# A change to a kernel

A Trainium2 kernel in Tile. Each change is traced through the code before it is run; then its result is given, and at the end why.

## The inputs

From the reference program:

~~~python
D_MODEL = 1024
BATCH = 1
SEQ = 512
DEPTH = 2
GLA_HEADS = 4
GLA_DK = D_MODEL // 2 // GLA_HEADS
GLA_DV = D_MODEL // GLA_HEADS
GLA_GATE_RANK = 16
GLA_TAU = 16.0
GLA_CHUNK = 64
NSA_HEADS = 16
NSA_GROUPS = 4
NSA_HPG = NSA_HEADS // NSA_GROUPS
NSA_HEAD_DIM = D_MODEL // NSA_HEADS
CMP_BLOCK = 32
CMP_STRIDE = 16
CMP_HIDDEN = 256
SLC_BLOCK = 64
SLC_TOP_N = 16
WINDOW = 512
Q_BLOCK = 128
ROPE_THETA = 500000.0
ROT_DIM = NSA_HEAD_DIM // 4
N_EXPERTS = 16
N_EXPERT_GROUPS = 4
EXPERTS_PER_GROUP = N_EXPERTS // N_EXPERT_GROUPS
TOP_K = 2
D_FF_EXPERT = D_MODEL // 4
DN_ALPHA = (2 * DEPTH) ** 0.25
DN_BETA = (8 * DEPTH) ** -0.25
LN_EPS = 1e-5
NEG = -1e30
BIG = 1e30
N_GLA_LAYERS = (DEPTH + 1) // 2
N_NSA_LAYERS = DEPTH // 2
GLA_IN = 2 * GLA_HEADS * GLA_DK + 2 * GLA_HEADS * GLA_DV + GLA_GATE_RANK
NSA_IN = NSA_HEADS * NSA_HEAD_DIM + 6 * NSA_GROUPS * NSA_HEAD_DIM + 3 * NSA_HEADS
kernel_name = 'hybrid_gla_nsa_moe_deepnorm'
_drawn_inputs = setup_inputs
def setup_inputs(seed: int = 0) -> dict:
    key = jax.random.key(seed)
    ks = jax.random.split(key, 20)
    f32 = jnp.float32
    def nrm(k, shape, scale):
        return jax.random.normal(k, shape, f32) * scale
    D = D_MODEL
    nG, nN = N_GLA_LAYERS, N_NSA_LAYERS
    cmp_in = CMP_BLOCK * NSA_HEAD_DIM
    return {
        'x': nrm(ks[0], (BATCH, SEQ, D), 1.0),
        'gla_w_in': nrm(ks[1], (nG, D, GLA_IN), D ** -0.5),
        'gla_w_gate_up': nrm(ks[2], (nG, GLA_GATE_RANK, GLA_HEADS * GLA_DK), GLA_GATE_RANK ** -0.5),
        'gla_b_gate': nrm(ks[3], (nG, GLA_HEADS * GLA_DK), 0.1),
        'gla_norm_g': 1.0 + nrm(ks[4], (nG, GLA_DV), 0.02),
        'gla_w_out': nrm(ks[5], (nG, GLA_HEADS * GLA_DV, D), DN_BETA * (GLA_HEADS * GLA_DV) ** -0.5),
        'nsa_w_in': nrm(ks[6], (nN, D, NSA_IN), D ** -0.5),
        'nsa_w_cmp_k1': nrm(ks[7], (nN, cmp_in, CMP_HIDDEN), cmp_in ** -0.5),
        'nsa_w_cmp_k2': nrm(ks[8], (nN, CMP_HIDDEN, NSA_HEAD_DIM), CMP_HIDDEN ** -0.5),
        'nsa_w_cmp_v1': nrm(ks[9], (nN, cmp_in, CMP_HIDDEN), cmp_in ** -0.5),
        'nsa_w_cmp_v2': nrm(ks[10], (nN, CMP_HIDDEN, NSA_HEAD_DIM), CMP_HIDDEN ** -0.5),
        'nsa_cmp_pe': nrm(ks[11], (nN, CMP_BLOCK, NSA_HEAD_DIM), 0.1),
        'nsa_w_out': nrm(ks[12], (nN, NSA_HEADS * NSA_HEAD_DIM, D), DN_BETA * (NSA_HEADS * NSA_HEAD_DIM) ** -0.5),
        'moe_w_router': nrm(ks[13], (D, N_EXPERTS), D ** -0.5),
        'moe_b_router': nrm(ks[14], (N_EXPERTS,), 0.01),
        'moe_w_gate': nrm(ks[15], (DEPTH, N_EXPERTS, D, D_FF_EXPERT), D ** -0.5),
        'moe_w_up': nrm(ks[16], (DEPTH, N_EXPERTS, D, D_FF_EXPERT), D ** -0.5),
        'moe_w_down': nrm(ks[17], (DEPTH, N_EXPERTS, D_FF_EXPERT, D), DN_BETA * D_FF_EXPERT ** -0.5),
        'ln_g': 1.0 + nrm(ks[18], (DEPTH, 2, D), 0.02),
        'ln_b': nrm(ks[19], (DEPTH, 2, D), 0.02),
    }
def setup_inputs(seed=0):
    import zlib
    import numpy as np
    out = dict(_drawn_inputs(seed))
    spreads = {}
    factors = {'gla_norm_g': 4.232, 'nsa_cmp_pe': 5.331}
    for name, (base, spread) in spreads.items():
        noise = np.random.default_rng([zlib.crc32(name.encode()), seed]).standard_normal(out[name].shape)
        drawn = base * np.exp(spread * noise) if base else spread * noise
        out[name] = __import__('jax').numpy.asarray(drawn.astype(out[name].dtype))
    for name, factor in factors.items():
        out[name] = (out[name] * factor).astype(out[name].dtype)
    return out
~~~

## The kernel

This version passes the check below. Parts that the changes do not touch are left out, as marked.

~~~python
import math
from contextlib import ExitStack, contextmanager
import concourse.bass as bass
import concourse.tile as tile
from concourse import mybir
from concourse._compat import with_exitstack
from concourse.masks import make_identity
F32 = mybir.dt.float32
F16 = mybir.dt.float16
BF16 = mybir.dt.bfloat16
I32 = mybir.dt.int32
U8 = mybir.dt.uint8
AF = mybir.ActivationFunctionType
OP = mybir.AluOpType
AX = mybir.AxisListType
P = 128
D = 1024
KT = 8
NT = 4
S = 512
WS = 64.0
IWS = 1.0 / WS
ALPHA = 4 ** 0.25
EPS = 1e-5
NE = 16
CAP = 96
# ... lines 27 to 33 stand in the diff
NHL = 4
HS = 16.0
NEG = -1e30
class Trunk:
    def __init__(self, ctx, tc, a, out):
        self.ctx, self.tc, self.nc, self.a, self.out = ctx, tc, tc.nc, a, out
        pool = lambda name, bufs, **kw: ctx.enter_context(tc.tile_pool(name=name, bufs=bufs, **kw))
        self.cst = pool("cst", 1)
        self.wp = pool("wp", 1)
        self.xp = pool("xp", 1)
        self.ps = pool("ps", 8, space=bass.MemoryType.PSUM)
        self.dr = pool("dr", 1, space=bass.MemoryType.DRAM)
        self.ph, self.big, self.na2 = None, None, 0
        self.wx, self.nwx, self.unit = None, 0, 0
        self.queue = []
        self.consts()
    @contextmanager
    def phase(self, name, na2=0):
        old = self.ph, self.big, self.na2
        with self.tc.tile_pool(name=name, bufs=1, reuse_waits="tile") as p:
            self.ph = p
            if na2:
                self.big, self.na2 = p, na2
            yield
        self.ph, self.big, self.na2 = old
    def later(self, *fns):
        self.queue.extend(fns)
    def pump(self, n=None):
        n = len(self.queue) if n is None else min(n, len(self.queue))
        for _ in range(n):
            self.queue.pop(0)()
    def drain(self):
        while self.queue:
            self.pump()
    def const(self, shape, dt, name):
        return self.cst.tile(shape, dt, name=name, tag=name)
    def bank(self, dt=F32):
        return self.ps.tile([P, 512] if dt == F32 else [P, 1024], dt, name="bank", tag="bank")
    def xtile(self, name):
        return self.xp.tile([P, D], F32, name=name, tag="x", bufs=5)
    def A2(self, name="A2"):
        return self.big.tile([P, D], F32, name=name, tag="A2", bufs=self.na2)
    def xt_tile(self, name="xt"):
        return self.xp.tile([P, 2, KT, P], F16, name=name, tag="T", bufs=5)
    def tmp(self, shape, dt, tag, bufs=2):
        return self.ph.tile(shape, dt, name=tag, tag=tag, bufs=bufs)
# ... lines 80 to 93 left out
    def bcast(self, name, row, n, pool=None, tag=None):
        t = (pool or self.cst).tile([P, n], F32, name=tag or name, tag=tag or name)
        self.nc.sync.dma_start(t, bass.AP(tensor=row.tensor, offset=row.offset, ap=[[0, P], [1, n]]))
        return t
    def ln_params(self, i):
        r = []
        for n in ("lng", "lnb"):
            row = self.a[n][i:i + 1]
            t = self.ph.tile([P, D], F32, name=n, tag="ln", bufs=2)
# ... lines 103 to 122 stand in the diff
        hl = self.const([P, 2, n], F16, name)
        nc.scalar.activation(hl[:, 0], src, AF.Copy, scale=scale)
        nc.vector.scalar_tensor_tensor(hl[:, 1], src, scale, hl[:, 0], op0=OP.mult, op1=OP.subtract)
        return hl
    def hilo(self, hi, lo, src):
        self.nc.scalar.activation(hi, src, AF.Copy)
        self.nc.vector.tensor_sub(lo, src, hi)
# ... lines 130 to 138 left out
        ps = self.bank()
# ... lines 140 to 145 left out
    def proj_moving(self, out, w, xt):
        nc = self.nc
        for k in range(KT):
            s = slice(k * 256, (k + 1) * 256)
            nc.tensor.matmul(out, xt[0][:, k], w[0][:, s], start=(k == 0), stop=False)
            nc.tensor.matmul(out, xt[0][:, k], w[1][:, s], start=False, stop=False)
            nc.tensor.matmul(out, xt[1][:, k], w[0][:, s], start=False, stop=(k == KT - 1))
    def load_x(self):
        nc, a = self.nc, self.a
        xT = [self.ph.tile([P, KT, S], F16, name=f"xT{i}", tag="xT", bufs=2) for i in range(2)]
        for k in range(0, KT, 2):
            st = self.wp.tile([P, 2048], F32, name="wst", tag="wst", bufs=NST)
# ... lines 158 to 166 left out
    def transpose_split(self, src, name):
        nc = self.nc
        xt = self.xt_tile(name)
        for half in range(2):
            ps = self.bank()
            for j in range(4):
                k = half * 4 + j
                nc.tensor.transpose(ps[:, j * P:(j + 1) * P], src[:, k * P:(k + 1) * P], self.identf)
            v = ps.rearrange("p (k t) -> p k t", k=4)
            self.hilo(xt[:, 0, half * 4:half * 4 + 4], xt[:, 1, half * 4:half * 4 + 4], v)
        return [xt[:, 0], xt[:, 1]]
    def rsqrt(self, v, n, name):
        nc = self.nc
        t = self.tmp([P, 3, n], F32, "rsq" + name, 2)
        y, u = t[:, 0], t[:, 1]
        nc.vector.tensor_scalar(u.bitcast(I32), v.bitcast(I32), 1, None, op0=OP.logical_shift_right)
        nc.vector.tensor_scalar(y.bitcast(I32), u.bitcast(I32), -1.0, float(0x5F3759DF), op0=OP.mult, op1=OP.add)
        for _ in range(3):
            nc.vector.scalar_tensor_tensor(u, y, -0.5, y, op0=OP.mult, op1=OP.mult)
# ... lines 186 to 224 stand in the diff
        xt = self.xT[t] = self.transpose_split(self.x[t], f"xt{t}")
        o = self.bank()[:, :NE]
        for k in range(KT):
            s = slice(k * NE, (k + 1) * NE)
# ... lines 229 to 235 stand in the diff
        W = a["gla_in"]
        wl = self.split_small(sm["gl"], KT * 16, "wl")
        wgu = self.const([16, 512], F32, "wgu")
        nc.sync.dma_start(wgu, a["gla_gu"])
        ps = self.bank()
        for k in range(KT):
            s = slice(k * 16, (k + 1) * 16)
            nc.tensor.matmul(ps[:16], wl[:, 0, s], xT[0][:, k, :], start=(k == 0), stop=False)
            nc.tensor.matmul(ps[:16], wl[:, 0, s], xT[1][:, k, :], start=False, stop=False)
            nc.tensor.matmul(ps[:16], wl[:, 1, s], xT[0][:, k, :], start=False, stop=(k == KT - 1))
# ... lines 246 to 287 left out
        q2, k2T, dec, PT = [None] * 4, [None] * 4, [], [None] * 4
# ... lines 289 to 363 left out
    def gla_out(self, q2, k2T, dec, PT, v, gr):
        nc = self.nc
        st = [None] * 4
        def heads(p):
# ... lines 368 to 371 left out
            for h in range(4):
                hs = slice(h * 256, (h + 1) * 256)
# ... lines 374 to 395 left out
            for h in range(4):
                hs = slice(h * 256, (h + 1) * 256)
# ... lines 398 to 411 left out
    def moe_consts(self):
        nc = self.nc
        ws = self.small["wr"]
# ... lines 415 to 430 left out
        self.before = self.const([P, P], F16, "before")
        nc.vector.tensor_scalar(self.before, jp, 0.0, None, op0=OP.is_gt)
        self.yslots = self.dr.tile([SLOTS, D], F32, name="yslots")
# ... lines 434 to 436 left out
    def route(self):
        nc = self.nc
        T = lambda shape, name, dt=F32: self.tmp(shape, dt, "rt_" + name, 1)
        V = nc.vector
        s = self.rs
        V.tensor_scalar(s, s, 0.5, 0.5, op0=OP.mult, op1=OP.add)
# ... lines 443 to 453 left out
        V.tensor_tensor(t2, t2, t3, op=OP.max)
# ... lines 455 to 469 left out
        V.tensor_scalar(pen, ing1, 1.0, 1e30, op0=OP.subtract, op1=OP.mult)
# ... lines 471 to 474 left out
        oh = T([P, 2, NT, NE], "oh")
# ... lines 476 to 478 left out
        o16 = T([P, NT, NE], "o16", F16)
        V.tensor_add(o16, oh[:, 0], oh[:, 1])
        pp = self.bank()
        for t in range(NT):
            for u in range(t + 1):
                nc.tensor.matmul(pp[:, t * NE:(t + 1) * NE], self.before if u == t else self.ones, o16[:, u],
                                 start=(u == 0), stop=(u == t))
        pc = pp[:, NT * NE:(NT + 1) * NE]
        for u in range(NT):
            nc.tensor.matmul(pc, self.ones, o16[:, u], start=(u == 0), stop=(u == NT - 1))
# ... lines 489 to 495 stand in the diff
        o2 = oh.rearrange("p c t e -> p c (t e)")
        V.tensor_mul(pr, o2, ov.rearrange("p t e -> p (t e)")[:, None, :].to_broadcast([P, 2, NT * NE]))
        sl = self.tmp([P, 2 * NT], F32, "rt_sl", 1)
        V.tensor_reduce(sl, pr.rearrange("p c (t e) -> p (c t) e", e=NE), axis=AX.X, op=OP.add)
        gi = self.tmp([P, 2 * NT], I32, "rt_gi", 2)
        V.tensor_scalar(gi, sl, float(SLOTS - 1), None, op0=OP.min)
        cm = self.tmp([P, 1], F32, "rt_cm", 1)
        V.tensor_reduce(cm, pc, axis=AX.X, op=OP.max)
        ci = self.tmp([P, 1], I32, "rt_ci", 2)
        V.tensor_copy(ci, cm)
        V.tensor_mul(pr, o2, s.rearrange("p t e -> p (t e)")[:, None, :].to_broadcast([P, 2, NT * NE]))
        gw = self.tmp([P, 2, NT], F32, "rt_gw", 2)
        V.tensor_reduce(gw.rearrange("p c t -> p (c t)"), pr.rearrange("p c (t e) -> p (c t) e", e=NE),
                        axis=AX.X, op=OP.add)
        sm = T([P, NT], "sm")
        V.tensor_add(sm, gw[:, 0], gw[:, 1])
        V.reciprocal(sm, sm)
        V.tensor_mul(gw, gw, sm[:, None, :].to_broadcast([P, 2, NT]))
        V.tensor_scalar(gw, gw, 1.0 / ALPHA, None, op0=OP.mult)
        gm = self.tmp([P, NT, NE], F32, "rt_gm", 2)
        V.tensor_mul(gm, oh[:, 0], gw[:, 0][:, :, None].to_broadcast([P, NT, NE]))
# ... lines 517 to 535 stand in the diff
            oh = self.tmp([P, NT, CAP], F16, "ohe", 3)
            for t in range(NT):
                nc.gpsimd.tensor_scalar(oh[:, t], self.icap, px[:, t, e:e + 1], None, op0=OP.is_equal)
            xh = self.tmp([P, 2, KT, CAP], F16, "xh", 2)
            for half in range(2):
                ps = self.bank()
                for j in range(4):
                    k = half * 4 + j
                    o = ps[:, j * CAP:(j + 1) * CAP]
                    for t in range(NT):
                        for i in range(2):
                            nc.tensor.matmul(o, xs[t][:, i, k * P:(k + 1) * P], oh[:, t], start=(t == 0 and i == 0),
# ... lines 548 to 560 stand in the diff
                    o = hp[:, (2 * i + fb) * CAP:(2 * i + fb + 1) * CAP]
                    for k in range(KT):
                        s = slice(k * 256 + fb * P, k * 256 + fb * P + P)
                        nc.tensor.matmul(o, w[0][:, s], xh[:, 0, k], start=(k == 0), stop=False)
                        nc.tensor.matmul(o, w[1][:, s], xh[:, 0, k], start=False, stop=False)
                        nc.tensor.matmul(o, w[0][:, s], xh[:, 1, k], start=False, stop=(k == KT - 1))
            sg = self.tmp([P, 2 * CAP], F32, "sg", 2)
            nc.scalar.activation(sg, hp[:, :2 * CAP], AF.Silu, scale=IWS)
            h = self.tmp([P, 2 * CAP], F32, "h", 2)
            nc.vector.scalar_tensor_tensor(h, hp[:, 2 * CAP:4 * CAP], HS * IWS, sg, op0=OP.mult, op1=OP.mult)
            hh = self.tmp([P, 2, 2, CAP], F16, "hh", 2)
            h3 = h.rearrange("p (f c) -> p f c", f=2)
# ... lines 573 to 578 stand in the diff
                for fb in range(2):
                    s = slice(fb * D + n * 512, fb * D + n * 512 + 512)
# ... lines 581 to 620 stand in the diff
                    ps = []
                    for w in (wg, wu):
                        b = self.bank()
                        for t in range(NT):
                            o = b[:, t * P:(t + 1) * P]
                            for k in range(KT):
                                s = slice(k * 256 + fb * P, k * 256 + fb * P + P)
                                nc.tensor.matmul(o, w[0][:, s], xT[t][0][:, k], start=(k == 0), stop=False)
                                nc.tensor.matmul(o, w[1][:, s], xT[t][0][:, k], start=False, stop=False)
                                nc.tensor.matmul(o, w[0][:, s], xT[t][1][:, k], start=False, stop=(k == KT - 1))
                        ps.append(b)
                    sg = self.A2("dsg")
                    nc.scalar.activation(sg[:, :S], ps[0], AF.Silu, scale=IWS)
                    nc.vector.scalar_tensor_tensor(sg[:, S:], ps[1], HS * IWS, sg[:, :S], op0=OP.mult, op1=OP.mult)
                    self.hilo(hh[:, 0, fb], hh[:, 1, fb], sg[:, S:])
                for t in range(NT):
                    ts = slice(t * P, (t + 1) * P)
                    for n in range(2):
                        py = self.bank()
                        for fb in range(2):
                            s = slice(fb * D + n * 512, fb * D + n * 512 + 512)
# ... lines 642 to 648 stand in the diff
        T = lambda shape, name, dt=BF16: self.tmp(shape, dt, name, 1)
        self.identb = T([P, P], "identb")
        nc.vector.tensor_copy(self.identb, self.identf)
# ... lines 652 to 677 left out
        nc.vector.tensor_add(x2, x2, w)
    def k_layout(self, kt, kf):
        nc = self.nc
# ... lines 681 to 700 stand in the diff
        rc = sm["rc"].rearrange("p (t d) -> p t d", t=NT)
        rs = sm["rs"].rearrange("p (t d) -> p t d", t=NT)
        ngw = self.split_small(sm["ng"], KT * 48, "ngs")
        kcA, kcB, vc = PT([P, P], "kcA"), PT([P, P], "kcB"), PT([P, 129], "vc")
        kA = [PT([P, 4, S], f"kA{b}") for b in range(2)]
        kB = [PT([P, 4, S], f"kB{b}") for b in range(2)]
        V = [[PT([P, 4, 129], f"V{b}{t}") for t in range(NT)] for b in range(2)]
        qA = [PT([P, NT, 4, P], f"qA{g}") for g in range(4)]
        qB = [PT([P, NT, S], f"qB{g}") for g in range(4)]
        gate = PT([P, NT, 16, 3], "gate", F32)
        PE = lambda shape, name, dt=F16: self.ph.tile(shape, dt, name=name, tag="pe", bufs=5)
        pl = {k: PE([P, 2, 8, 130], "pl" + k) for k in "kv"}
        flat = lambda v: v.rearrange("p j h d -> p (j h d)")
        def gates():
            gb = self.bank()
            for t in range(NT):
                o = gb[:, t * 48:(t + 1) * 48]
                for k in range(KT):
                    s = slice(k * 48, (k + 1) * 48)
                    nc.tensor.matmul(o, xt[t][0][:, k], ngw[:, 0, s], start=(k == 0), stop=False)
                    nc.tensor.matmul(o, xt[t][0][:, k], ngw[:, 1, s], start=False, stop=False)
                    nc.tensor.matmul(o, xt[t][1][:, k], ngw[:, 0, s], start=False, stop=(k == KT - 1))
            g1 = gate.rearrange("p t h b -> p (t h b)")
            nc.scalar.activation(g1, gb[:, :NT * 48], AF.Tanh, scale=0.5 * IWS)
            nc.vector.tensor_scalar(g1, g1, 0.5, 0.5, op0=OP.mult, op1=OP.add)
        def evac_c(kind):
            def evac(tp, ps):
                cf = PE([P, 8, 2, 64], "cf", F32)
                src = ps.rearrange("p j h d -> p (j h) d")
                nc.scalar.activation(cf[:, :, 0], src, AF.Copy, scale=IWS)
                nc.scalar.activation(cf[:, :, 1], src, AF.Copy, scale=IWS)
                def post(j):
                    pt = self.bank()
                    for g in range(4):
                        nc.tensor.transpose(pt[:, g * P:(g + 1) * P], cf[:, j * 4 + g].rearrange("p a d -> p (a d)"),
                                            self.identf)
                    t = tp * 2 + j
                    for par in range(2):
                        r = slice(par * 64, par * 64 + 64)
                        sv = pt[r].rearrange("p (g c o e) -> p g c o e", g=4, o=8, e=2)[:, :, :, :, par]
                        dv = lambda i: pl[kind][r, i, :, 0:128].rearrange(
                            "p o (g c) -> p g c o", g=4)[:, :, t * 8:t * 8 + 8]
                        for g in range(4):
                            nc.scalar.copy(dv(0)[:, g], sv[:, g])
                            nc.vector.tensor_sub(dv(1)[:, g], sv[:, g], dv(0)[:, g])
# ... lines 746 to 748 left out
        def compress(kind, b, w):
            p = pl[kind]
            if b == 0:
                pe = sm["pe"].rearrange("p (s o) -> p o s", s=2)
                nc.scalar.copy(p[:, 0, :, 128:130], pe)
                nc.vector.tensor_sub(p[:, 1, :, 128:130], pe, p[:, 0, :, 128:130])
                hm[kind] = T([P, 2, 2, P], "hm" + kind), self.split_small(sm["w2" + kind], 128, "w2" + kind)
            h, w2 = hm[kind]
            o = self.bank()[:, :129]
            for j in range(16):
                ws = slice(j * P, (j + 1) * P)
                rhs = [p[:, i, j % 8, j // 8:j // 8 + 129] for i in range(2)]
                nc.tensor.matmul(o, w[0][:, ws], rhs[0], start=(j == 0), stop=False)
                nc.tensor.matmul(o, w[0][:, ws], rhs[1], start=False, stop=False)
                nc.tensor.matmul(o, w[1][:, ws], rhs[0], start=False, stop=(j == 15))
            bias = T([P, 1], "cb", F32, 2)
            nc.vector.tensor_scalar(bias, o[:, 128:129], IWS, None, op0=OP.mult)
            hx = T([P, 2, P], "hx", F32, 2)
            nc.vector.tensor_scalar(hx[:, 0], o[:, 0:128], IWS, bias, op0=OP.mult, op1=OP.add)
            nc.scalar.activation(hx[:, 1], hx[:, 0], AF.Tanh, scale=0.5)
            nc.vector.scalar_tensor_tensor(hx[:, 0], hx[:, 1], 1.0, hx[:, 0], op0=OP.add, op1=OP.mult)
            self.hilo(h[:, b, 0], h[:, b, 1], hx[:, 0])
            if b == 1:
                self.later(lambda: compress2(kind))
        def compress2(kind):
            h, w2 = hm[kind]
            po = self.bank()[:, :64]
            for b in range(2):
                ws = slice(b * 64, (b + 1) * 64)
# ... lines 778 to 792 left out
            def post():
                pt = self.bank(F16)
                nc.tensor.transpose(pt[:, 0:128], kt[:, 0:128], self.ident)
# ... lines 796 to 801 stand in the diff
            def evac(tp, ps):
                kf = T([P, 2, 4, 64], "kf", F32, 2)
                nc.scalar.activation(flat(kf), flat(ps), AF.Copy, scale=IWS)
                self.rope(kf, bc(rc, tp), bc(rs, tp), [P, 2, 4, 8])
                kt = PE([P, 8, 198], "kt")
# ... lines 807 to 809 left out
                def post(i, n):
                    pt = self.bank(F16)
                    for jh in range(8):
                        nc.tensor.transpose(pt[:n, jh * P:(jh + 1) * P], kt[:, jh, i * 128:i * 128 + n], self.ident)
                    dst = (kA, kB)[i][b][:n, :, tp * 256:(tp + 1) * 256].rearrange("p g (j k) -> p g j k", j=2)
                    src = pt[:n].rearrange("p (j g k) -> p g j k", j=2, g=4)
                    if i == 0:
                        nc.scalar.copy(dst, src)
                    else:
                        nc.vector.tensor_copy(dst, src)
# ... lines 820 to 831 left out
        def evac_q(g):
            def evac(tp, ps):
# ... lines 834 to 838 left out
                for j in range(2):
                    qt = QT[g][:, tp * 2 + j]
                    nc.scalar.copy(qt[:, :, 64:128], qf[:, j])
                    nc.vector.tensor_sub(qt[:, :, 0:64], qf[:, j], qt[:, :, 64:128])
                def post():
                    pt = self.bank(F16)
                    for j in range(2):
                        for h in range(4):
                            nc.tensor.transpose(pt[:, (j * 4 + h) * P:(j * 4 + h + 1) * P],
# ... lines 848 to 854 stand in the diff
            mm = T([P, 3, NT, 4], "mm", F32, 2)
            def cmp():
                mc = self.bank()
# ... lines 858 to 861 left out
                        c = (t * 4 + h) * 32
                        nc.tensor.matmul(mc[:, c:c + 32], qA[g][:, t, h], kcA[:, g * 32:(g + 1) * 32], start=False,
                                         stop=(t == 3 and h == 3), skip_group_check=True)
# ... lines 865 to 874 stand in the diff
                        nc.tensor.matmul(o, qA[g][:, t, h0 + i], kA[b][:, g, :n], start=True, stop=False)
                        nc.tensor.matmul(o[:, n - P:], self.identb, self.mq, start=False, stop=True)
                    nc.vector.tensor_reduce(mm[:, b, t, h0:h0 + hb], sc[:, :hb * n].rearrange("p (h n) -> p h n", h=hb),
                                            axis=AX.X, op=OP.max)
            def fin():
                mt = QT[g][:, :, :, 128:134].rearrange("p t h (b e) -> p b t h e", b=3)
                nc.vector.tensor_scalar(mt[:, :, :, :, 0], mm, -1.0, None, op0=OP.mult)
                nc.vector.scalar_tensor_tensor(mt[:, :, :, :, 1], mm, -1.0, mt[:, :, :, :, 0], op0=OP.mult,
                                               op1=OP.subtract)
            def post(tp):
                pt = self.bank(F16)
                for j in range(2):
                    for h in range(4):
                        c = (j * 4 + h) * P
                        nc.tensor.transpose(pt[:70, c:c + P], QT[g][:, tp * 2 + j, h, 64:134], self.ident)
                nc.scalar.copy(qB[g][:70, tp * 2:tp * 2 + 2].rearrange("p t q -> p (t q)"), pt[:70])
# ... lines 891 to 900 stand in the diff
            for j in range(2):
# ... lines 902 to 921 stand in the diff
        return kcA, kcB, vc, kA, kB, V, qA, qB, gate
    def nsa_attn(self, T, kcA, kcB, vc, kA, kB, V, qA, qB, gate):
# ... lines 924 to 927 left out
        def split(hi, lo, src, diag):
# ... lines 929 to 935 left out
        def cmp_scores(t):
# ... lines 937 to 939 left out
            for g in range(4):
                gs = slice(g * 32, (g + 1) * 32)
# ... lines 942 to 950 left out
        def scores(t, g, b):
            ph = self.wp.tile([P, 4, 2, S], F16, name="ph", tag="wst", bufs=NST)
            for j in range(t, -1, -1):
                st = self.bank()
# ... lines 955 to 965 left out
        def pv(t, g, b, ph):
            ob = self.bank()
            for h in range(4):
                hs = slice(h * P, (h + 1) * P)
# ... lines 970 to 975 left out
        def cmp_pv(g, pch):
            gs = slice(g * 32, (g + 1) * 32)
            ob = self.bank()
            for h in range(4):
                hs = slice(h * P, (h + 1) * P)
# ... lines 981 to 1000 left out
        order = [(t, g, b) for t in (3, 2, 1, 0) for g in range(4) for b in range(2)]
# ... lines 1002 to 1030 left out
def trunk_kernel(ctx: ExitStack, tc: tile.TileContext, a, out, stage=99):
# ... lines 1032 to 1035 left out
    for layer in range(2):
        if layer == 0:
            with m.phase("gla", 8):
                with m.phase("glap"):
                    g = m.gla(m.load_x())
                with m.phase("glao"):
                    m.out_proj_begin([m.load_unit(a["gla_out"][u]) for u in range(4)], *m.ln_params(0))
                    m.gla_out(*g)
        else:
# ... lines 1045 to 1055 stand in the diff
def layout(inputs):
    import numpy as np
    f = {k: np.ascontiguousarray(np.asarray(v)) for k, v in inputs.items()}
# ... lines 1059 to 1063 left out
    gw = f["gla_w_in"][0]
    nw = f["nsa_w_in"][0]
    x = f["x"][0]
    half = 8
# ... lines 1068 to 1082 left out
    wg, wu, wd = f["moe_w_gate"], f["moe_w_up"], f["moe_w_down"]
# ... lines 1084 to 1106 left out
~~~

## The check

Each version is built for the chip and then run in the instruction-level simulator with its race detector on. The run must end, and the outputs must be finite and agree with the reference within bounds. A version can fail by a data race, a semaphore race, a deadlock, NaN or inf, wrong values, a read of memory that it has not written, or a refusal by the build. The simulator fills memory that was never written with NaN and refuses most reads of bytes that still belong to an earlier tile. Tile gives a tile its slot at its first write; tiles of one tag take their slots in the order in which the code first writes them, while other ready work may be reordered; a deadlock over slots is found when the kernel is built.

## Change 1, to the kernel above

~~~diff
--- before.py
+++ after.py
@@ -27,7 +27,8 @@
 SLOTS = NE * CAP
 GTOP = 16.0
 NWX = 3
-PUMP = 4
+PUMP = 5
+NSA_FIRST = (4, 6, 8, 0)
 WCH = 2
 NB = 12
 NST = 3
@@ -103,20 +104,25 @@
             self.nc.sync.dma_start(t, bass.AP(tensor=row.tensor, offset=row.offset, ap=[[0, P], [1, D]]))
             r.append(t)
         return r
-    def load_unit(self, src):
-        nc = self.nc
+    def load_unit(self, src, after=(), wx=None):
+        nc, tc = self.nc, self.tc
         i = self.unit
         self.unit += 1
         st = self.wp.tile([P, 2048], F32, name="wst", tag="wst", bufs=NST)
         nc.sync.dma_start(st, src)
-        if self.wx is not None and i % (NHL + self.nwx) >= NHL:
+        if wx is None:
+            wx = self.wx is not None and i % (NHL + self.nwx) >= NHL
+        if wx:
             hl = self.wx.tile([P, 2, 2048], F16, name="whx", tag="whx", bufs=self.nwx)
         else:
             hl = self.wp.tile([P, 2, 2048], F16, name="whl", tag="whl", bufs=NHL)
-        for c in range(WCH):
-            s = slice(c * 2048 // WCH, (c + 1) * 2048 // WCH)
-            nc.scalar.activation(hl[:, 0, s], st[:, s], AF.Copy, scale=WS)
-            nc.vector.scalar_tensor_tensor(hl[:, 1, s], st[:, s], WS, hl[:, 0, s], op0=OP.mult, op1=OP.subtract)
+        with ExitStack() as order:
+            for ins in after:
+                order.enter_context(tc.issue_after(ins.ins))
+            for c in range(WCH):
+                s = slice(c * 2048 // WCH, (c + 1) * 2048 // WCH)
+                nc.scalar.activation(hl[:, 0, s], st[:, s], AF.Copy, scale=WS)
+                nc.vector.scalar_tensor_tensor(hl[:, 1, s], st[:, s], WS, hl[:, 0, s], op0=OP.mult, op1=OP.subtract)
         return hl[:, 0], hl[:, 1]
     def split_small(self, src, n, name, scale=WS):
         nc = self.nc
@@ -186,39 +192,45 @@
             nc.vector.tensor_mul(u, u, v)
             nc.vector.scalar_tensor_tensor(y, u, 1.5, y, op0=OP.add, op1=OP.mult)
         return y
-    def layer_norm(self, r, sums, lng, lnb, t):
-        nc = self.nc
+    def ln_stats(self, r, half):
+        if half == 0:
+            self.bn = self.tmp([P, 2, 6], F32, "bn", 4)
+        self.nc.vector.bn_stats(self.bn[:, half], r[:, half * 512:half * 512 + 512])
+    def layer_norm(self, r, lng, lnb):
+        nc = self.nc
+        V = nc.vector
         st = self.tmp([P, 6], F32, "lnst", 4)
-        if len(sums) == 2:
-            nc.vector.tensor_scalar(st[:, 0:1], sums[0], sums[1], -1.0 / D, op0=OP.add, op1=OP.mult)
-        else:
-            nc.vector.tensor_scalar(st[:, 0:1], sums[0], -1.0 / D, None, op0=OP.mult)
-        junk = self.tmp([P, D], F16, "junk", 1)
-        nc.scalar.activation(junk, r, AF.Square, bias=st[:, 0:1], accum_out=st[:, 1:2])
-        nc.vector.tensor_scalar(st[:, 2:3], st[:, 1:2], 1.0 / D, EPS / (ALPHA * ALPHA), op0=OP.mult, op1=OP.add)
-        y = self.rsqrt(st[:, 2:3], 1, "l")
-        nc.vector.scalar_tensor_tensor(r, r, st[:, 0:1], lng, op0=OP.add, op1=OP.mult)
-        nc.vector.scalar_tensor_tensor(r, r, y, lnb, op0=OP.mult, op1=OP.add)
-        return r
+        mean, v, u, z = st[:, 0:1], st[:, 2:3], st[:, 3:4], st[:, 4:5]
+        V.bn_aggr(st[:, 0:2], self.bn.rearrange("p a b -> p (a b)"))
+        V.tensor_scalar(v, st[:, 1:2], 2.0 ** 26, EPS / (ALPHA * ALPHA) * 2.0 ** 26, op0=OP.mult, op1=OP.add)
+        V.tensor_scalar(u.bitcast(I32), v.bitcast(I32), 1, None, op0=OP.logical_shift_right)
+        V.tensor_scalar(z.bitcast(I32), u.bitcast(I32), -1.0, float(0x5F3759DF) - 2.0 ** 31, op0=OP.mult, op1=OP.add)
+        for c in (3.0, 12.0, 768.0):
+            V.tensor_scalar(u, v, z, z, op0=OP.mult, op1=OP.mult)
+            V.scalar_tensor_tensor(z, u, c, z, op0=OP.subtract, op1=OP.mult)
+        for h in range(2):
+            s = slice(h * 512, h * 512 + 512)
+            V.scalar_tensor_tensor(r[:, s], r[:, s], mean, lng[:, s], op0=OP.subtract, op1=OP.mult)
+            V.scalar_tensor_tensor(r[:, s], r[:, s], z, lnb[:, s], op0=OP.mult, op1=OP.add)
     def out_proj_begin(self, w, lng, lnb):
         self.op = w, lng, lnb
-        self.oT, self.xT, self.sums = [None] * NT, [None] * NT, [None] * NT
+        self.oT, self.xT = [None] * NT, [None] * NT
         self.rs = self.xp.tile([P, NT, NE], F32, name="rs", tag="rs", bufs=2)
     def out_proj(self, t, half):
         nc = self.nc
         w, lng, lnb = self.op
         if half == 0:
             self.r = self.xtile(f"r{t}")
-            self.sums[t] = self.tmp([P, 2], F32, "rsum", 4)
-        r, sums = self.r, self.sums[t]
+        r = self.r
         ps = self.bank()
         for u in range(2):
             self.proj_moving(ps[:, u * 256:(u + 1) * 256], w[half * 2 + u], self.oT[t])
         hs = slice(half * 512, half * 512 + 512)
-        nc.vector.scalar_tensor_tensor(r[:, hs], ps, IWS / ALPHA, self.x[t][:, hs], op0=OP.mult, op1=OP.add,
-                                       accum_out=sums[:, half:half + 1])
+        nc.vector.scalar_tensor_tensor(r[:, hs], ps, IWS / ALPHA, self.x[t][:, hs], op0=OP.mult, op1=OP.add)
+        self.ln_stats(r, half)
         if half == 1:
-            self.x[t] = self.layer_norm(r, [sums[:, 0:1], sums[:, 1:2]], lng, lnb, t)
+            self.layer_norm(r, lng, lnb)
+            self.x[t] = r
             self.later(lambda: self.finish(t))
     def finish(self, t):
         nc = self.nc
@@ -229,7 +241,7 @@
             nc.tensor.matmul(o, xt[0][:, k], self.wr[:, 0, s], start=(k == 0), stop=False)
             nc.tensor.matmul(o, xt[0][:, k], self.wr[:, 1, s], start=False, stop=False)
             nc.tensor.matmul(o, xt[1][:, k], self.wr[:, 0, s], start=False, stop=(k == KT - 1))
-        nc.scalar.activation(self.rs[:, t], o, AF.Tanh, scale=0.5 * IWS)
+        self.scored = nc.scalar.activation(self.rs[:, t], o, AF.Tanh, scale=0.5 * IWS)
     def gla(self, xT):
         nc, a = self.nc, self.a
         sm = self.small
@@ -489,7 +501,7 @@
         pos = pp[:, :NT * NE].rearrange("p (t e) -> p t e", t=NT)
         px = self.tmp([P, NT, NE], F32, "rt_px", 2)
         V.scalar_tensor_tensor(px, pos, 1.0, o16, op0=OP.add, op1=OP.mult)
-        V.tensor_scalar(px, px, -1.0, None, op0=OP.add)
+        self.routed = V.tensor_scalar(px, px, -1.0, None, op0=OP.add)
         ov = T([P, NT, NE], "ov")
         V.tensor_add(ov, px, self.ebase[:, None, :].to_broadcast([P, NT, NE]))
         pr = T([P, 2, NT * NE], "pr")
@@ -517,19 +529,28 @@
         g2 = T([P, NT, NE], "g2")
         V.tensor_mul(g2, oh[:, 1], gw[:, 1][:, :, None].to_broadcast([P, NT, NE]))
         V.tensor_add(gm, gm, g2)
-        return px, gi, gw, gm, ci
-    def moe(self, layer, xT, lng, lnb, last=False):
+        fit = T([P, 1], "fit")
+        V.tensor_scalar(fit, cm, float(CAP), None, op0=OP.is_le)
+        gs = T([P, NT, NE], "gs")
+        V.tensor_scalar(gs, gm, fit, None, op0=OP.mult)
+        gh = self.tmp([P, NT, NE, 2], F16, "rt_gh", 1)
+        V.tensor_copy(gh[..., 0], gs)
+        V.tensor_sub(gh[..., 1], gs, gh[..., 0])
+        return px, gi, gh, gm, ci
+    def moe(self, layer, xT, lng, lnb, prefetch=None):
         nc, a = self.nc, self.a
-        px, gi, gw, gm, ci = self.route()
+        px, gi, gh, gm, ci = self.route()
         xs = []
         for t in range(NT):
             v = self.tmp([P, 2, D], F16, "xs", NT)
-            self.hilo(v[:, 0], v[:, 1], self.x[t])
+            nc.scalar.activation(v[:, 0], self.x[t], AF.Copy)
+            nc.gpsimd.tensor_sub(v[:, 1], self.x[t], v[:, 0])
             xs.append(v)
         W, XH = {}, {}
         def load(e):
             if e < NE:
-                W[e] = [self.load_unit(a["moe"][layer, e, i]) for i in range(3)]
+                after = (self.routed, self.scored) if e == 1 else ()
+                W[e] = [self.load_unit(a["moe"][layer, e, i], after) for i in range(3)]
         def dispatch(e):
             if e >= NE:
                 return
@@ -548,13 +569,18 @@
                                              stop=(t == NT - 1 and i == 1))
                 v = ps[:, :4 * CAP].rearrange("p (k c) -> p k c", k=4)
                 self.hilo(xh[:, 0, half * 4:half * 4 + 4], xh[:, 1, half * 4:half * 4 + 4], v)
-            XH[e] = xh
+            o = ps[:CAP, 4 * CAP:4 * CAP + 2]
+            for t in range(NT):
+                nc.tensor.matmul(o, oh[:, t], gh[:, t, e], start=(t == 0), stop=(t == NT - 1))
+            g = self.tmp([P, 3], F32, "gslot", 2)
+            nc.scalar.activation(g[:CAP, 1:3], o, AF.Copy, scale=IWS / HS, accum_out=g[:CAP, 0:1])
+            XH[e] = xh, g[:CAP, 0:1]
         load(0)
         dispatch(0)
         load(1)
         for e in range(NE):
             wg, wu, wd = W.pop(e)
-            xh = XH.pop(e)
+            xh, gs = XH.pop(e)
             hp = self.bank()
             for i, w in enumerate((wg, wu)):
                 for fb in range(2):
@@ -573,6 +599,8 @@
             self.hilo(hh[:, 0], hh[:, 1], h3)
             dispatch(e + 1)
             load(e + 2)
+            if e == NE - 2 and prefetch:
+                prefetch()
             y = self.A2("y")
             for n in range(2):
                 py = self.bank()
@@ -581,40 +609,25 @@
                     nc.tensor.matmul(py[:CAP], hh[:, 0, fb], wd[0][:, s], start=(fb == 0), stop=False)
                     nc.tensor.matmul(py[:CAP], hh[:, 0, fb], wd[1][:, s], start=False, stop=False)
                     nc.tensor.matmul(py[:CAP], hh[:, 1, fb], wd[0][:, s], start=False, stop=(fb == 1))
-                nc.scalar.activation(y[:CAP, n * 512:(n + 1) * 512], py[:CAP], AF.Copy, scale=IWS / HS)
+                nc.scalar.activation(y[:CAP, n * 512:(n + 1) * 512], py[:CAP], AF.Copy, scale=gs)
             nc.sync.dma_start(self.yslots[e * CAP:(e + 1) * CAP, :], y[:CAP])
-        fs = []
+        for c, t in ((0, 0), (0, 1), (1, 0), (0, 2), (1, 1), (0, 3), (1, 2), (1, 3)):
+            j = c * NT + t
+            nc.gpsimd.indirect_dma_start(
+                out=self.x[t], out_offset=None, in_=self.yslots[:],
+                in_offset=bass.IndirectOffsetOnAxis(ap=gi[:, j:j + 1], axis=0), compute_op=OP.add)
+        self.dense_moe(layer, xT, gm, ci)
         for t in range(NT):
-            y = self.wp.tile([P, 2, D], F32, name="yg", tag="wst", bufs=NST)
-            for c in range(2):
-                j = c * NT + t
-                nc.gpsimd.indirect_dma_start(
-                    out=y[:, c], out_offset=None, in_=self.yslots[:],
-                    in_offset=bass.IndirectOffsetOnAxis(ap=gi[:, j:j + 1], axis=0))
-            f = self.A2("f")
-            nc.scalar.activation(f, y[:, 0], AF.Copy, scale=gw[:, 0, t:t + 1])
-            nc.vector.scalar_tensor_tensor(f, y[:, 1], gw[:, 1, t:t + 1], f, op0=OP.mult, op1=OP.add)
-            fs.append(f)
-        self.dense_moe(layer, xT, gm, ci, fs)
-        xo = []
-        for t in range(NT):
-            sums = self.tmp([P, 2], F32, "rsum", 4)
-            r = self.xtile(f"r{t}")
-            nc.vector.scalar_tensor_tensor(r, self.x[t], 1.0, fs[t], op0=OP.mult, op1=OP.add,
-                                           accum_out=sums[:, 0:1])
-            self.x[t] = self.layer_norm(r, [sums[:, 0:1]], lng, lnb, t)
-            if not last:
-                xo.append(self.transpose_split(self.x[t], f"xt{t}"))
-        return xo
-    def dense_moe(self, layer, xT, gm, ci, fs):
+            for half in range(2):
+                self.ln_stats(self.x[t], half)
+            self.layer_norm(self.x[t], lng, lnb)
+    def dense_moe(self, layer, xT, gm, ci):
         nc, tc, a = self.nc, self.tc, self.a
         load = nc.values_load(ci[0:1, 0:1], min_val=0, max_val=2 * S)
         with tc.If(load > CAP):
-            for t in range(NT):
-                nc.vector.memset(fs[t], 0.0)
             nc.vector.tensor_scalar(gm, gm, IWS / HS, None, op0=OP.mult)
             with tc.For_i(0, NE, 1) as e:
-                wg, wu, wd = (self.load_unit(a["moe"][layer, bass.ds(e, 1), i].rearrange("o p f -> (o p) f"))
+                wg, wu, wd = (self.load_unit(a["moe"][layer, bass.ds(e, 1), i].rearrange("o p f -> (o p) f"), wx=True)
                               for i in range(3))
                 hh = self.A2("dhh").bitcast(F16).rearrange("p (i f s) -> p i f s", i=2, f=2)
                 for fb in range(2):
@@ -642,7 +655,7 @@
                             nc.tensor.matmul(py, hh[:, 0, fb, ts], wd[0][:, s], start=(fb == 0), stop=False)
                             nc.tensor.matmul(py, hh[:, 0, fb, ts], wd[1][:, s], start=False, stop=False)
                             nc.tensor.matmul(py, hh[:, 1, fb, ts], wd[0][:, s], start=False, stop=(fb == 1))
-                        f = fs[t][:, n * 512:(n + 1) * 512]
+                        f = self.x[t][:, n * 512:(n + 1) * 512]
                         nc.vector.scalar_tensor_tensor(f, py, gm[:, t, bass.ds(e, 1)], f, op0=OP.mult, op1=OP.add)
     def nsa_consts(self):
         nc = self.nc
@@ -681,20 +694,20 @@
         nc.scalar.copy(kt[..., 0:64], kf)
         nc.vector.tensor_copy(kt[..., 64:128], kt[..., 0:64])
         nc.vector.tensor_sub(kt[..., 128:192], kf, kt[..., 0:64])
-    def nsa(self, xt):
+    def nsa(self, first):
         nc, a = self.nc, self.a
         self.nsa_consts()
         base = self.ph
         T = lambda shape, name, dt=F16, bufs=1: self.tmp(shape, dt, name, bufs)
         PT = lambda shape, name, dt=F16: base.tile(shape, dt, name=name, tag=name, bufs=1)
         with self.phase("nsap"):
-            n = self.nsa_proj(xt, T, PT)
+            n = self.nsa_proj(first, T, PT)
             self.drain()
         with self.phase("nsaa", 2):
             self.out_proj_begin([self.load_unit(a["nsa_out"][u]) for u in range(4)], *self.ln_params(2))
             self.nsa_attn(T, *n)
         return self.xT
-    def nsa_proj(self, xt, T, PT):
+    def nsa_proj(self, first, T, PT):
         nc, a = self.nc, self.a
         sm = self.small
         W = a["nsa_in"]
@@ -796,6 +809,7 @@
                 nc.tensor.transpose(pt[:70, 128:256], kt[:, 128:198], self.ident)
                 nc.scalar.copy(kcA, pt[:, 0:128])
                 nc.scalar.copy(kcB[:70], pt[:70, 128:256])
+                maxima(0)
             self.later(post)
         bc = lambda t, tp: t[:, tp * 2:tp * 2 + 2][:, :, None, :].to_broadcast([P, 2, 4, 8])
         def evac_k(b):
@@ -848,7 +862,7 @@
                                                 QT[g][:, tp * 2 + j, h, 0:128], self.ident)
                     nc.scalar.copy(flat(qA[g][:, tp * 2:tp * 2 + 2]), pt)
                 self.later(post)
-                if tp == 1:
+                if tp == 1 and g:
                     maxima(g)
             return evac
         def maxima(g):
@@ -865,10 +879,10 @@
                 m = mm[:, 2].rearrange("p t h -> p (t h)")
                 nc.vector.tensor_reduce(m, mc.rearrange("p (a c) -> p a c", c=32), axis=AX.X, op=OP.max)
                 nc.vector.tensor_scalar(m, m, -30000.0, None, op0=OP.max)
-            def part(t, b):
+            def part(t, b, h1):
                 n = (t + 1) * P
                 hb = (4, 2, 1, 1)[t]
-                for h0 in range(0, 4, hb):
+                for h0 in range(h1, h1 + (4, 4, 2, 2)[t], hb):
                     sc = self.bank()
                     for i in range(hb):
                         o = sc[:, i * n:(i + 1) * n]
@@ -891,10 +905,10 @@
             self.later(cmp)
             for t in range(NT):
                 for b in range(2):
-                    self.later(lambda t=t, b=b: part(t, b))
+                    for h1 in range(0, 4, (4, 4, 2, 2)[t]):
+                        self.later(lambda t=t, b=b, h1=h1: part(t, b, h1))
             self.later(fin, lambda: post(0), lambda: post(1))
-        steps = [("c", "k", 4), ("c", "v", 5), ("k", 0, 6), ("v", 0, 7), ("k", 1, 8), ("v", 1, 9)]
-        steps += [("q", g, g) for g in range(4)]
+        steps = [("c", "k"), ("k", 0), ("k", 1), ("q", 0)]
         evacs = {"c": evac_c, "k": evac_k, "v": evac_v, "q": evac_q}
         def project(kind, arg, w, tp):
             ps = self.bank()
@@ -902,20 +916,31 @@
                 self.proj_moving(ps[:, j * 256:(j + 1) * 256], w, xt[tp * 2 + j])
             self.pump(PUMP)
             evacs[kind](arg)(tp, ps.rearrange("p (j h d) -> p j h d", j=2, d=64))
-        ws = [self.load_unit(W[steps[i][2]]) for i in range(4)]
+        ws = first
+        xt = [None] * NT
         for tp in range(2):
+            ps = [self.bank() for _ in range(4)]
+            for j in range(2):
+                t = tp * 2 + j
+                xt[t] = self.transpose_split(self.x[t], f"xt{t}")
+                for i in range(4):
+                    self.proj_moving(ps[i][:, j * 256:(j + 1) * 256], ws[i], xt[t])
+                    if j == 0:
+                        self.pump(PUMP)
             for i in range(4):
-                project(steps[i][0], steps[i][1], ws[i], tp)
-        srcs = [a["ck1"][0], a["ck1"][1], W[8], a["cv1"][0], a["cv1"][1], W[9]] + [W[g] for g in range(4)]
-        run = [("k", 0), ("k", 1), steps[4], ("v", 0), ("v", 1)] + steps[5:]
+                evacs[steps[i][0]](steps[i][1])(tp, ps[i].rearrange("p (j h d) -> p j h d", j=2, d=64))
+        srcs = [a["ck1"][0], a["ck1"][1], W[1], W[2], W[3], W[5], W[7], W[9], a["cv1"][0], a["cv1"][1]]
+        run = [("ck", 0), ("ck", 1), ("q", 1), ("q", 2), ("q", 3), ("c", "v"), ("v", 0), ("v", 1), ("cv", 0), ("cv", 1)]
         ws = [self.load_unit(srcs[i]) for i in range(2)]
         gates()
         for i, r in enumerate(run):
             if i + 2 < len(srcs):
                 ws.append(self.load_unit(srcs[i + 2]))
-            if len(r) == 2:
-                self.pump()
-                compress(*r, ws[i])
+            if r[0] in ("ck", "cv"):
+                if i == 0:
+                    self.pump()
+                compress(r[0][1], r[1], ws[i])
+                self.pump(PUMP)
             else:
                 for tp in range(2):
                     project(r[0], r[1], ws[i], tp)
@@ -1045,11 +1070,14 @@
             if stage < 2:
                 break
             with m.phase("nsa"):
-                m.nsa(m.xT)
+                m.nsa(first)
         if stage >= 2 * layer + 1:
             with m.phase(f"moe{layer}", 6), tc.tile_pool(name=f"wx{layer}", bufs=1, reuse_waits="tile") as wx:
                 m.wx, m.nwx = wx, NWX
-                m.xT = m.moe(layer, m.xT, *m.ln_params(2 * layer + 1), last=bool(layer))
+                def prefetch():
+                    first.extend(m.load_unit(a["nsa_in"][u], wx=False) for u in NSA_FIRST)
+                first = []
+                m.moe(layer, m.xT, *m.ln_params(2 * layer + 1), prefetch=None if layer else prefetch)
                 m.wx = None
     for t in range(NT):
         nc.sync.dma_start(out[t * P:(t + 1) * P, :], m.x[t])
~~~

### Trace

1. Hunks in order.
 - Constants: `PUMP` goes from 4 to 5; `NSA_FIRST` is new.
 - `load_unit`: `after` and `wx` arguments; tags wst, whl, whx.
 - `ln_stats`/`layer_norm`: bn tile [P,2,6], lnst [P,6]; the result is normalised in place.
 - `finish` and `route`: instruction handles `scored` and `routed`; new tiles fit, gs, gh.
 - `moe`: xs low half on GpSimd, gate matmul into columns 384:386, tile gslot, accumulating gathers into `self.x[t]`, `prefetch` at e = 14.
 - `dense_moe`: accumulates into `self.x[t]` and loads through whx.
 - `nsa`/`nsa_proj`: takes `first`; `maxima(0)` moves into the compress2 post; `part` gets `h1`; the step order and the pumping change.
 - `trunk_kernel`: the `first` list and its closure.

2. `load_unit`. Does `after` name instructions that exist? For e = 1, `load(1)` runs after `route()` set `routed` (Vector), and `finish` set `scored` (Scalar). Both are earlier in the code, so the edges point backwards and cannot form a cycle by themselves.

3. `layer_norm` arithmetic. v is 2^26 times the variance plus epsilon. The seed constant less 2^31 sets the sign bit, so z = -y0; the sum stays above -2^31 because u is at most about 1.07e9. Pass c = 3: (vy²-3)(-y) = 2·y1. Pass c = 12: 4(v·y1²-3)·2·y1 = -16·y2. Pass c = 768: 256(v·y2²-3)·(-16·y2) = 8192·y3. Since 8192 = 2^13 cancels the root of 2^26, z is the wanted reciprocal root. lnst columns 0 to 4 are each written before they are read. The two bn halves fill all 12 values before `bn_aggr`. Values close.

4. Gate matmul. `o = ps[:CAP, 4 * CAP:4 * CAP + 2]` ends at column 386 of 512, inside the bank. Its start clears the written-bits of the bank, yet the earlier four groups are complete and only the bits clear, as the Trainium skill's "PSUM — Partial Sum Buffer" page states. The hilo readers of columns 0:384 share the bank, and Tile orders same-bank accesses of two engines. gslot has 2 buffers: gslot(e+1) is written in trip e while gslot(e) feeds `scale=gs`; gslot(e+2) comes after those reads. No fault.

5. Accumulating gathers. Each `x[t]` gets two adds, c = 0 and c = 1. The skill's "DMA: Bandwidth & Descriptors" page warns that an accumulate beside another access of the same bytes loses writes unless the earlier semaphore is waited for. Both name the same tile `self.x[t]`, so Tile supplies that wait, and accumulate is issued from GpSimd as required. Every yslots row is written: 16 experts times 96 rows. On overflow `fit` is 0, so the rows are zero and the dense path adds into x. The GpSimd subtraction for xs touches SBUF only.

6. Prefetch slots. At e = 14 four units are written to whl, which has 4 slots. Earlier holders are units of experts up to 15, whose readers need no further whl or wst slot. The three wst slots hold the first three sources and the fourth follows the first conversion. `dense_moe` uses whx, three units on three slots, so `first` stays intact. No cycle.

7. Weight order. NSA_FIRST (4, 6, 8, 0) matches c/k, k0, k1, q0. `srcs` pairs ck1 0, ck1 1, W1, W2, W3, W5, W7, W9, cv1 0, cv1 1 with `run` index by index. The indices agree.

8. Pumping. The removed code ran `self.pump()`, the whole queue, before every compress; now it stands under `if i == 0`. Question: are the posts that write `pl["v"]` traced before `compress("v", 0)`? The evac_c closing lines 746-748 are left out. `post(j)` is defined to be called for two values of j, and the old full `pump()` before compress fits queued posts; `hm` must be created there too. The queueing itself is therefore inferred, with two entries per tp.

9. The queue by hand. After the tp loop the entries are those of c/k, k0, k1 and q0, and i = 0 pumps all. i = 0: `compress("k", 0)`, then `pump(5)` on an empty queue. i = 1: `compress("k", 1)` queues compress2; `pump(5)` takes n = 1 and runs it, and it queues its post. i = 2, tp 0: `pump(5)` has one entry, the post, which calls `maxima(0)`.

10. Length of a `maxima` call. cmp is 1. Parts per b are 1, 1, 2, 2 for t = 0 to 3, that is 6, and 12 for two b. fin and two posts add 3. The total is 16.

11. Continuing, queue length after each evac:
 - i = 2: tp 0 gives 16 + 1 = 17; tp 1 gives 12 + 1 + 16 = 29.
 - i = 3: 24 + 1 = 25, then 20 + 17 = 37.
 - i = 4: 32 + 1 = 33, then 28 + 17 = 45.
 - i = 5, c/v: tp 0 pumps to 40 and appends two posts at positions 41 and 42; tp 1 pumps to 37, then 39.
 - i = 6 and i = 7: four projects pump 20.
 From i = 5 tp 1 to the end of i = 7, 25 entries run. Since `self.queue.pop(0)` is FIFO and 40 entries stood ahead of the first v post, 15 still stand ahead at i = 8. The left-out evac_v lines may append entries, but those land behind and cannot advance the posts; no printed line drains between.

12. At i = 8 the branch is `if r[0] in ("ck", "cv")`, i is not 0, so `compress("v", 0)` is traced at once. With b = 0 it writes `p[:, 0, :, 128:130]` and `p[:, 1, :, 128:130]`, only the position columns. Then `rhs = [p[:, i, j % 8, j // 8:j // 8 + 129] ...]` feeds the matmul: columns 0 to 128, of which 0 to 127 have no writer in the program so far. Their writers are `dv(0)` and `dv(1)` in `post`, traced later. Tile derives order from traced order, so it makes those later writes wait on the reads, not the reverse.

13. Could the slot hold something harmless? `pl["v"]` takes its slot of tag "pe" (5 buffers) at that first write. pl k, the cf tiles and the kt tiles have already gone through those slots, so the columns hold an earlier tile's bytes, or NaN if the earlier tile did not cover them. The first matmul of `compress("v", 0)` reads them. `compress("v", 1)` follows after only five more entries, with at least 10 of the 15 still ahead, so it has the same defect.

14. Weighing. The normalisation, gate path, gathers and prefetch close. The compress read precedes its writers in traced order on every schedule, so it is certain given queued posts, whose call line is left out. It is met at the v compress matmul as a read of bytes that still belong to another tile; NaN in the values is the next likeliest form. The forecast is a refused read.

Verdict before the run: it reads memory that it has not written, or goes out of bounds (chance of passing: 10 in 100).

### Result

The version read memory that it had not written, or went out of bounds.

~~~text
RuntimeError: Attempt to read data for sbuf tensor plv_6817 (id: 466) accessed memory that's potentially conflicting with
  - QT_7878 (line 724, id: 510)
~~~

## Trying a fix

Steps 11 to 13 found this: `plv_6817` (id 466) is read while `QT_7878` (id 510) still owns the bytes; line 724 is the shared `PE` lambda, tag "pe". A repair must trace the queued v posts before `compress("v", 0)`; a full pump there does.

~~~diff
--- before.py
+++ after.py
@@ -938,5 +938,5 @@
                 ws.append(self.load_unit(srcs[i + 2]))
             if r[0] in ("ck", "cv"):
-                if i == 0:
+                if r[1] == 0:
                     self.pump()
                 compress(r[0][1], r[1], ws[i])
~~~

At i = 8 the pump empties the entries present, so the v posts write columns 0 to 127 before the compress reads them; i = 0 keeps its pump. FIFO order ends the uses of QT 1 to 3 before the first v post writes `pl["v"]`, which leaves it and two cf tiles on five slots. No project bank is held then. The remaining risk is a later fault that this stop hid, or one in left-out lines. Chance of passing: 86 in 100.

The patched version passed the check.

The pass confirms that tracing the v posts before `compress("v", 0)` clears the refused read; it does not show the queue counts, and the patched version was not run on a chip. The patch cures the fault. It gives up rationing at i = 8, where 15 queued `maxima` entries are traced in one go. The slot count in the forecast rests partly on left-out lines, such as the `post` call of `evac_c`.

## Why change 1 failed

The deciding rule is Tile's: traced order fixes dependencies, so a read traced before its writer gets old bytes. Before the change, c/v was projected in the first `tp` loop with no `maxima` entries ahead of its posts, and the full `self.pump()` ahead of every compress would have traced any post still queued; the change took away both. A chip would be harmed: the matmuls would consume stale bytes and the compressed values would be wrong (not run).

The trace in hindsight. Steps 10 to 13 decided it. A recount of the queue lengths agrees.

Step 12 is false in one detail: "columns 0 to 128" holds for `j` 0 to 7; for `j` 8 to 15 the slice takes columns 1 to 129. Both slices still take in unwritten columns: 0 to 127 in the first, 1 to 127 in the second.

Step 8's two posts per `tp` and the contents of `evac_v` rested on left-out lines; the `post` of `compress2` and its `self.later(post)` are printed. The failing result fits them and settles step 13's doubt: the old holder was a `QT` tile, which its list did not name. The patched version's pass showed no second fault.

To carry over. When a change limits how many deferred closures run per call, or adds many to the same FIFO, count the entries standing ahead of each closure that writes a tile, and check that it is traced before the first reader of the bytes that it writes.
